# A change to a kernel

A Trainium2 kernel in Tile. Each change is traced through the code before it is run; then its result is given, and at the end why.

## The inputs

From the reference program:

~~~python
D_MODEL = 1024
BATCH = 1
SEQ = 512
DEPTH = 1
N_META = 16
CHUNK = 128
ROPE_BASE = 10000.0
EPS = 1e-6
MLA_HEADS = 8
MLA_Q_LORA = 384
MLA_KV_LORA = 256
MLA_NOPE = 64
MLA_ROPE = 32
MLA_V = 64
MLA_QK = MLA_NOPE + MLA_ROPE
RET_HEADS = 8
RET_DK = 64
RET_DV = 128
PEER_HEADS = 8
PEER_NKEYS = 128
PEER_EXPERTS = PEER_NKEYS * PEER_NKEYS
PEER_DQ = 128
PEER_TOPK = 16
PEER_BLOCK = 256
IN_SIZES = (MLA_Q_LORA, MLA_KV_LORA, MLA_ROPE, RET_HEADS * RET_DK, RET_HEADS * RET_DK,
            RET_HEADS * RET_DV, RET_HEADS * RET_DV, D_MODEL, D_MODEL)
IN_WIDTH = sum(IN_SIZES)
POOL_WINDOWS = (2, 4, 8, 16)
POOL_GROUPS = len(POOL_WINDOWS)
POOL_WIDTH = D_MODEL // 2
POOL_GW = POOL_WIDTH // POOL_GROUPS
N_HEADS = 16
HEAD_DIM = 64
N_KV_GROUPS = 2
HPG = N_HEADS // N_KV_GROUPS
NSA_WIDTH = N_HEADS * HEAD_DIM
KV_WIDTH = N_KV_GROUPS * HEAD_DIM
CMP_LEN = 32
CMP_STRIDE = 16
CMP_HIDDEN = 256
SEL_BLOCK = 64
N_SEL = 16
WINDOW = 512
Q_BLOCK = 64
SEL_BONUS = 1e4
NEG_INF = -1e30
def setup_inputs(seed=0):
    out = dict(first_inputs(seed))
    for name, value in second_inputs(seed + 1).items():
        if name != "x":
            out[name + "_2"] = value
    return out
def setup_inputs(seed=0):
    import zlib
    import numpy as np
    out = dict(_drawn_inputs(seed))
    spreads = {}
    factors = {'g_q_lora': 7.112,
     'g_kv_lora': 6.195,
     'g_qk_q': 7.521,
     'g_qk_k': 6.839,
     'g_ret_gn': 24.659,
     'pe_k_2': 57.013,
     'pe_v_2': 36.078,
     'g_ffn': 7.332,
     'norm_mix_2': 7.263,
     'pool_scale_2': 4.249,
     'w_ck1_2': 5.246,
     'w_ck2_2': 5.031,
     'norm_mlp_2': 3.056}
    for name, (base, spread) in spreads.items():
        noise = np.random.default_rng([zlib.crc32(name.encode()), seed]).standard_normal(out[name].shape)
        drawn = base * np.exp(spread * noise) if base else spread * noise
        out[name] = __import__('jax').numpy.asarray(drawn.astype(out[name].dtype))
    for name, factor in factors.items():
        out[name] = (out[name] * factor).astype(out[name].dtype)
    return out
~~~

## The kernel

This version passes the check below. Parts that the changes do not touch are left out, as marked.

~~~python
import math
from contextlib import ExitStack
import numpy as np
import concourse.bass as bass
import concourse.tile as tile
from concourse import mybir
F32 = mybir.dt.float32
F32R = mybir.dt.float32r
U32 = mybir.dt.uint32
I32 = mybir.dt.int32
AF = mybir.ActivationFunctionType
OP = mybir.AluOpType
AX = mybir.AxisListType
P = 128
T = 512
M = 16
L = T + M
NT = T // P
D = 1024
KD = D // P
EPS = 1e-6
NEG = -1e30
GT = 3
TD = 3 * P
TB = 16
NTB = TD // TB
SLOT = 8 * L
def _chunks(w, width):
    k, n = w.shape
    a = w.reshape(k // P, P, n // width, width).transpose(2, 1, 0, 3)
    return np.ascontiguousarray(a).reshape(n // width, P, (k // P) * width)
def _cols(v):
    return np.ascontiguousarray(np.asarray(v).reshape(-1, P).T)
def _rope_tab(pos, half, base=10000.0):
    inv = (np.float32(base) ** (-np.arange(half, dtype=np.float32) / np.float32(half))).astype(np.float32)
    ang = pos.astype(np.float32)[:, None] * inv[None, :]
    return np.cos(ang).astype(np.float32), np.sin(ang).astype(np.float32)
def _constants():
    f = np.float32
    ident = np.eye(P, dtype=f)
# ... lines 41 to 83 left out
C_ID, C_MASK, C_TRI, C_ONE, C_IOTA, C_INV, C_END = 0, 128, 640, 768, 772, 900, 1220
K_INV, K_CMP = 0, 64
# ... lines 86 to 140 left out
G_MIX, G_QL, G_KVL, G_FFN, G_MIX2, G_MLP2, G_FIN, G_POOL = 0, 8, 11, 13, 21, 29, 37, 45
def build(tc, A, OUT, tap=None):
    nc = tc.nc
    es = ExitStack()
    V, S, G, TE = nc.vector, nc.scalar, nc.gpsimd, nc.tensor
    if tap is None:
        tap = lambda *a: None
    def pool(name, bufs=1, stack=es, **kw):
        if kw.get("space") != bass.MemoryType.DRAM:
            kw["reuse_waits"] = "tile"
        return stack.enter_context(tc.tile_pool(name=name, bufs=bufs, **kw))
    cp = pool("cst")
    dp = pool("dram", space=bass.MemoryType.DRAM)
    banks = {}
    def psum(tag, n, stack):
        banks[tag] = (pool("psum" + tag, stack=stack, space=bass.MemoryType.PSUM), n)
    def bank(tag, name):
        p, n = banks[tag]
        return p.tile([P, 512], F32, name=name, tag=tag, bufs=n)
    def mmps(name="mm"):
        return bank("mm", name)
    def tpps(name="tp"):
        return bank("tp", name)
    cst = cp.tile([P, C_IOTA], F32, name="cstt")
    nc.sync.dma_start(cst, A["cst"][:, :C_IOTA])
    gcol = cp.tile([P, 49], F32, name="gcolt")
    nc.sync.dma_start(gcol, A["gcol"])
    eps = cp.tile([P, 1], F32, name="epst")
    V.memset(eps, EPS)
    ident = cst[:, C_ID:C_ID + P]
    ones = cst[:, C_ONE:C_ONE + 1]
    flip = [0]
    def split(src, hi, lo, lo_eng=None):
        S.copy(hi, src)
        (lo_eng or V).tensor_tensor(lo, src, hi.bitcast(F32), op=OP.subtract)
    wts = {}
    def weight_pool(stack, words=2048, tag="w", bufs=2):
        wts[tag] = (pool("wts" + tag, stack=stack), words, bufs)
    def weights(ap, n, lo_pool=3, tag="w"):
        wp, words, bufs = wts[tag]
        raw = wp.tile([P, words], F32, name=tag + "r", bufs=bufs)
        nc.sync.dma_start(raw[:, :n], ap)
        hi = wp.tile([P, words], F32R, name=tag + "h", bufs=2)
        lo = wp.tile([P, words], F32R, name=tag + "l", bufs=2)
        flip[0] += 1
        if isinstance(lo_pool, int):
            lo_pool = V if flip[0] % lo_pool else G
        split(raw[:, :n], hi[:, :n], lo[:, :n], lo_pool)
        return hi, lo
    def kview(pair, kt, width):
        return tuple([t[:, k * width:(k + 1) * width] for k in range(kt)] for t in pair)
    def wfm(name, c, kt=KD, width=P, c0=0):
        n = kt * width
        return kview(weights(A[name][c][:, c0:c0 + n], n, 2), kt, width)
    def mm3(out, l, r, first, last):
        (lh, ll), (rh, rl) = l, r
        TE.matmul(out, lh, rh, start=first, stop=False)
        TE.matmul(out, lh, rl, start=False, stop=False)
        TE.matmul(out, ll, rh, start=False, stop=last)
    def fm(out, w, act, c0, t0, n, kt=KD):
        for i, (a, b) in enumerate(((0, 0), (0, 1), (1, 0))):
            for k in range(kt):
                TE.matmul(out, w[a][k][:, c0:c0 + P], act[b][k][:, t0:t0 + n],
                          start=i == 0 and k == 0, stop=i == 2 and k == kt - 1)
    def tm(out, w, act, c0, n, t0, m, kt=KD):
        for i, (a, b) in enumerate(((0, 0), (1, 0), (0, 1))):
            for k in range(kt):
                TE.matmul(out, act[a][k][:, t0:t0 + m], w[b][k][:, c0:c0 + n],
                          start=i == 0 and k == 0, stop=i == 2 and k == kt - 1)
    def toks(n):
        return [(t, t * P, min(P, n - t * P)) for t in range((n + P - 1) // P)]
    def rstd_cols(sqs, n, width, out):
        ps = tpps(name="ssq")
        for t, t0, m in toks(n):
            for k, s in enumerate(sqs):
                TE.matmul(ps[:m, t:t + 1], s[:, t0:t0 + m], ones, start=k == 0, stop=k == len(sqs) - 1)
        for a, b, m in ((0, NT, P),) + (((NT, NT + 1, M),) if n > T else ()):
            S.activation(out[:m, a:b], ps[:m, a:b], AF.Sqrt, scale=1.0 / width, bias=eps[:m])
            V.reciprocal(out[:m, a:b], out[:m, a:b])
    def ks(t):
        return [t[:, k] for k in range(t.shape[1])]
    class Squares:
        def __init__(self, tp, n):
            self.tp, self.n, self.acc = tp, n, None
        def add(self, x, eng=None):
            q = two(self.tp, "sq")[:, :self.n]
            S.activation(q, x, AF.Square)
            if self.acc is None:
                self.acc = q
            else:
                (eng or G).tensor_tensor(self.acc, self.acc, q, op=OP.add)
        def row(self):
            n = self.n
            col = cp.tile([P, 8], F32, name="ncol", bufs=2)
            rstd_cols([self.acc], n, D, col)
            row = two(self.tp, "row")
            ps = tpps(name="nb")
            for t, t0, m in toks(T):
                TE.matmul(ps[:, t0:t0 + m], col[:m, t:t + 1].to_broadcast([m, P]), ident, start=True, stop=True)
            S.copy(row[:, :T], ps)
            if n > T:
                ps = tpps(name="nb")
                TE.matmul(ps[:, :M], col[:M, NT:NT + 1].to_broadcast([M, P]), ident[:M, :M], start=True, stop=True)
                S.copy(row[:, T:n], ps[:, :M])
            return row[:, :n]
    def norm_fm(src, sqs, g0, put):
        row = sqs.row()
        for k in range(KD):
            xn = two(sqs.tp, "xn")[:, :sqs.n]
            V.scalar_tensor_tensor(xn, src[k][:, :sqs.n], gcol[:, g0 + k:g0 + k + 1], row, op0=OP.mult, op1=OP.mult)
            put(k, xn)
    def put_split(hi, lo):
        def f(k, x):
            split(x, hi[k], lo[k], G if k % 3 == 2 else V)
        return f
    def rope_op(dst, src, c, sn, sp, shape, tp, add=None):
        m, h, w = shape
        hf = w // 2
        a = tp.tile([P, max(h, 4) * w if h > 1 else w], F32, name=f"ropea{h}", bufs=2)
        b = tp.tile([P, max(h, 4) * w if h > 1 else w], F32, name=f"ropeb{h}", bufs=2)
        a = a[:m, :h * w].rearrange("p (h d) -> p h d", h=h)
        b = b[:m, :h * w].rearrange("p (h d) -> p h d", h=h)
        if len(c) == 1:
            V.tensor_tensor(a, src, c[0], op=OP.mult)
        else:
            V.tensor_tensor(a[:, :, :hf], src[:, :, :hf], c[0], op=OP.mult)
            V.tensor_tensor(a[:, :, hf:], src[:, :, hf:], c[1], op=OP.mult)
        V.tensor_tensor(b[:, :, :hf], src[:, :, hf:], sn, op=OP.mult)
        V.tensor_tensor(b[:, :, hf:], src[:, :, :hf], sp, op=OP.mult)
        (add or G).tensor_tensor(dst, a, b, op=OP.add)
    def rope_tab(rope, off, w, m, h):
        hf = w // 2
        c = rope[:m, off:off + w][:, None, :].to_broadcast([m, h, w])
        sn = rope[:m, off + w:off + w + hf][:, None, :].to_broadcast([m, h, hf])
        sp = rope[:m, off + w + hf:off + 2 * w][:, None, :].to_broadcast([m, h, hf])
        return (c,), sn, sp
    def big(pool_, name, dt=F32, words=SLOT):
        return pool_.tile([P, words], dt, name=name, tag="s")
    def two(tp, name="t2", dt=F32):
        return tp.tile([P, L], dt, name=name, tag="t2")
    xp = pool("xhalf")
    def halves(name, tag, dt=F32):
        h = [xp.tile([P, 4, L], dt, name=name, tag=tag, bufs=2) for _ in range(2)]
        return h, [h[k // 4][:, k % 4] for k in range(KD)]
    hd = dp.tile([KD, P, T], F32, name="hd")
# ... lines 286 to 292 left out
    sp_ = pool("slots", bufs=10, stack=st)
    t2 = pool("mtwo", bufs=7, stack=st)
    sm_ = pool("msmall", stack=st)
    stm = ExitStack()
    tp = pool("mtmp", stack=stm)
    def half_slot(name, dt=F32):
        return sp_.tile([P, 4, L], dt, name=name, tag="h")
    def flat(t, n):
        return t.rearrange("p k t -> p (k t)")[:, :n]
    def mtwo(name="m2"):
        return tp.tile([P, L], F32, name=name, tag="m2", bufs=7)
    tap("norm1")
    src = A["hT"].rearrange("p (k t) -> p k t", k=KD)
    _, h1 = halves("h1", "xa")
    sqs = Squares(t2, L)
    for k in range(KD):
        nc.sync.dma_start(h1[k], src[:, k])
        sqs.add(h1[k], V if k % 2 else G)
    hn = (ks(hp.tile([P, KD, L], F32R, name="hnh")), halves("hnl", "xb", F32R)[1])
    rope = tp.tile([P, 320], F32, name="ropet")
    nc.sync.dma_start(rope, A["rope"][:, :320])
    gqk = tp.tile([P, 192], F32, name="gqkt")
    nc.sync.dma_start(gqk, A["gqk"].to_broadcast([P, 192]))
    norm_fm(h1, sqs, G_MIX, put_split(*hn))
    tap("latent")
    PIECES = ((0, L // 2), (L // 2, L))
    def latent(c, wname, kt, g0, n, pieces, rst):
        sq = []
        for k in range(kt):
            w = wfm(wname, k)
            s = mtwo()
            for a, b in pieces:
                ps = mmps()
                fm(ps[:, :b - a], w, hn, 0, a, b - a)
                g = gcol[:, g0 + k:g0 + k + 1]
                S.activation(c[0][k][:, a:b], ps[:, :b - a], AF.Copy, scale=g)
                V.scalar_tensor_tensor(c[1][k][:, a:b], ps[:, :b - a], g, c[0][k][:, a:b].bitcast(F32),
                                       op0=OP.mult, op1=OP.subtract)
                S.activation(s[:, a:b], ps[:, :b - a], AF.Square)
            sq.append(s)
        rstd_cols(sq, n, kt * P, rst)
        return c
    rq = tp.tile([P, 8], F32, name="rq")
    rkv = tp.tile([P, 8], F32, name="rkv")
    cq = latent(tuple(ks(half_slot(n, F32R)) for n in ("cqh", "cql")), "w_cq", 3, G_QL, T, ((0, T),), rq)
    c = ks(half_slot("ckv", F32R))
    ckv = latent((c[:2], c[2:]), "w_ckv", 2, G_KVL, L, PIECES, rkv)
    wkp = wfm("w_kpe", 0, width=32)
    kpe = tp.tile([P, 5, 32], F32, name="kpe")
    ssp = tp.tile([P, 8], F32, name="ssp")
    x = mtwo()
    for a, b in PIECES:
        ps = mmps()
        for k in range(KD):
            mm3(ps[:32, :b - a], (wkp[0][k], wkp[1][k]), (hn[0][k][:, a:b], hn[1][k][:, a:b]), k == 0, k == KD - 1)
        S.copy(x[:32, a:b], ps[:32, :b - a])
    pt = tpps(name="kpp")
    for t, t0, m in toks(L):
        TE.transpose(pt[:m, t * 32:(t + 1) * 32], x[:32, t0:t0 + m], ident[:32, :32])
    for t0, t1, m in ((0, NT, P), (NT, NT + 1, M)):
        h = t1 - t0
        pv = pt[:m, t0 * 32:t1 * 32].rearrange("p (t d) -> p t d", t=h)
        x = mtwo()
        xv = [x[:m, b * P:b * P + h * 32].rearrange("p (t d) -> p t d", t=h) for b in range(2)]
        S.activation(xv[0], pv, AF.Square)
        V.tensor_reduce(ssp[:m, t0:t1], xv[0], axis=AX.X, op=OP.add)
        V.tensor_tensor(xv[1], pv, gqk[:m, None, 160:192].to_broadcast([m, h, 32]), op=OP.mult)
# ... lines 360 to 362 left out
    ssq = tp.tile([P, NT, 8], F32, name="ssqq")
    sc = tp.tile([P, NT, 8], F32, name="scq")
    r2 = tp.tile([P, NT], F32, name="r2")
    V.tensor_tensor(r2, rq[:, :NT], rq[:, :NT], op=OP.mult)
    vm = tp.tile([P, 512], F32, name="vm")
    G.memset(vm, 0.0)
    qT, kT = [], []
    def mla_q(c):
# ... lines 371 to 373 left out
        for t, t0, m in toks(T):
# ... lines 375 to 383 left out
            x = tp.tile([P, 4, 32], F32, name="qx", bufs=2)
# ... lines 385 to 392 left out
        S.activation(z, z, AF.Sqrt, scale=1.0 / 96, bias=eps)
# ... lines 394 to 396 left out
    def mla_kv(c, va):
        w = wfm("w_ukv", c, 2, 512)
        kT.append(half_slot("kT"))
        for t, t0, m in toks(L):
# ... lines 401 to 414 left out
            rk = tp.tile([P, 4], F32, name="rk", bufs=2)[:m]
# ... lines 416 to 434 left out
    ktm = half_slot("rkt")[:, :, :T]
    def fm_pieces(w, pieces):
        x = two(t2)
        for a, b in pieces:
            ps = mmps()
            fm(ps[:, :b - a], w, hn, 0, a, b - a)
            S.copy(x[:, a:b], ps[:, :b - a])
        return x
    def ret_rope(x, j, n):
        C, Sn, xs = two(t2), two(t2), two(t2)
        nc.sync.dma_start(C[:, :n], A["ret"][j][:, :n])
        nc.sync.dma_start(Sn[:, :n], A["ret"][j][:, L:L + n])
        for b in range(4):
            nc.scalar.dma_start(xs[b * 32:b * 32 + 32, :n], x[(b ^ 1) * 32:(b ^ 1) * 32 + 32, :n])
        V.tensor_tensor(C[:, :n], x[:, :n], C[:, :n], op=OP.mult)
        V.tensor_tensor(xs[:, :n], xs[:, :n], Sn[:, :n], op=OP.mult)
        return C, xs
    def ret_k(j):
        r, xs = ret_rope(fm_pieces(wfm("w_rk", j), PIECES), j, L)
        G.tensor_tensor(kf[:, j], r, xs, op=OP.add)
        pt = mmps()
        for t, t0, m in ((0, 0, P), (1, P, P), (2, 2 * P, P), (3, T, M)):
            TE.transpose(pt[:m, t * P:(t + 1) * P], kf[:, j, t0:t0 + m], ident)
        V.tensor_copy(ktm[:, :3, j * P:(j + 1) * P], pt[:, :3 * P].rearrange("p (t c) -> p t c", t=3))
        V.tensor_copy(ktm[:M, 3, j * P:(j + 1) * P], pt[:M, 3 * P:])
    def ret_q(j):
        r, xs = ret_rope(fm_pieces(wfm("w_rq", j), ((0, T),)), 4 + j, T)
        for b in range(2):
            h = slice(b * 64, b * 64 + 64)
            (V if b else G).tensor_tensor(qz[2 * j + b][h, :T], r[h, :T], xs[h, :T], op=OP.add)
# ... lines 465 to 475 left out
    for j in range(2):
        pms.append(tp.tile([P, 8, M], F32, name=f"pm{j}"))
# ... lines 478 to 481 left out
    def mla_attend(i, c):
        n, t0 = (i + 1) * P, i * P
        mx = tp.tile([P, 3, 4], F32, name="mx", bufs=2)
        sm = tp.tile([P, 4], F32, name="sm", bufs=2)
# ... lines 486 to 515 left out
        pt = tpps()
        TE.transpose(pt[:, :P], pm.rearrange("p h k -> p (h k)"), ident)
        pT = tp.tile([P, T], F32, name="pT", bufs=2)
# ... lines 519 to 522 left out
        for j in range(i + 1):
# ... lines 524 to 526 left out
            pT = tp.tile([P, T], F32, name="pT", bufs=2)
# ... lines 528 to 541 left out
    def state():
        return sm_.tile([P, 4, P], F32, name="wst", bufs=2)
    wst = state()
    for h in range(8):
        x = fm_pieces(wfm("w_rv", h), PIECES)
        pt = tpps()
# ... lines 548 to 552 left out
        pt = tpps()
        TE.transpose(pt[:M, :P], x[:, T:L], ident)
        vmt = sm_.tile([M, P], F32, name="vmt", bufs=2)
# ... lines 556 to 564 left out
    ggn = sm_.tile([P, 8], F32, name="ggn")
    nc.sync.dma_start(ggn, A["ggn"])
    V.tensor_scalar(ggn, ggn, 0.5, None, op0=OP.mult)
    yrh = [half_slot("yrh", F32R) for _ in range(2)]
    yrl = yp_.tile([P, KD, T], F32R, name="yrl")
    yr = ([x for h in yrh for x in ks(h[:, :, :T])], ks(yrl))
    def ret_chunk(t):
        nonlocal wst
        t0 = t * P
        for jj in range(2):
# ... lines 575 to 578 left out
            sT = yp_.tile([P, 4, P], F32, name="sT", bufs=2)
# ... lines 580 to 587 left out
            st6 = sm_.tile([P, 4, 6], F32, name="st6", bufs=2)
            mv = sm_.tile([P, 4, 2], F32, name="mv", bufs=2)
# ... lines 590 to 592 left out
            rs = sm_.tile([P, 2, 4], F32, name="rs", bufs=2)
# ... lines 594 to 596 left out
            y = yp_.tile([P, 4, P], F32, name="ry", bufs=2)
# ... lines 598 to 607 left out
            z = yp_.tile([P, 4, P], F32, name="yz", bufs=2)
            V.tensor_tensor(z, pt.rearrange("p (h t) -> p h t", h=4), gg[jj][:, :, t0:t0 + P], op=OP.mult)
            split(z, yrh[jj][:, :, t0:t0 + P], yrl[:, 4 * jj:4 * jj + 4, t0:t0 + P], G)
        if t + 1 < NT:
            po = bank("o", "kv")
            for h in range(8):
                b = h % 2 * 64
                TE.matmul(po[b:b + 64, h // 2 * P:(h // 2 + 1) * P], ktm[:, t, h * 64:(h + 1) * 64],
                          rv[t // 2][:, t % 2, h * P:(h + 1) * P], start=True, stop=True)
            w = state()
            V.tensor_tensor(w, po.rearrange("p (j e) -> p j e", j=4), wst, op=OP.add)
            wst = w
    for h in range(8):
        w = wfm("w_rg", h)
        ps = mmps()
        fm(ps, w, hn, 0, 0, T)
        th, z = two(t2), two(t2)
        S.activation(th[:, :T], ps, AF.Tanh, scale=0.5)
        S.activation(z[:, :T], ps, AF.Copy, scale=ggn[:, h:h + 1])
        V.scalar_tensor_tensor(gg[h // 4][:, h % 4, :T], th[:, :T], 1.0, z[:, :T], op0=OP.add, op1=OP.mult)
    for t in range(NT):
        ret_chunk(t)
    tap("merge1")
    def gate(name, c):
        w = wfm(name, c)
        ps = mmps()
        fm(ps, w, hn, 0, 0, T)
        x = two(t2)[:, :T]
        S.activation(x, ps, AF.Tanh, scale=0.5)
        return x
    def gated(name, c, act, kt, x):
        w = wfm(name, c, kt)
        ps = mmps()
        fm(ps, w, act, 0, 0, T, kt)
        V.scalar_tensor_tensor(x, x, 1.0, ps, op0=OP.add, op1=OP.mult)
    def merged(a, b, mg, d):
        G.tensor_tensor(a, a, b, op=OP.add)
        S.activation(mg[0][d], a, AF.Copy, scale=0.5)
        V.scalar_tensor_tensor(mg[1][d], a, 0.5, mg[0][d].bitcast(F32), op0=OP.mult, op1=OP.subtract)
    mg = tuple([x for _ in range(2) for x in ks(half_slot(n, F32R)[:, :, :T])] for n in ("mgh", "mgl"))
    for c in range(KD):
        x = gate("w_za", c)
        gated("w_mla", c, oT, 4, x)
        y = gate("w_zr", c)
        gated("w_ret", c, yr, KD, y)
        merged(x, y, mg, c)
    sty.close()
    _, h1 = halves("h1", "xa")
    for k in range(KD):
        nc.sync.dma_start(h1[k][:, :T], src[:, k, :T])
    qst = ExitStack()
    qp = pool("ntwo", bufs=7, stack=qst, side="right")
    sqs = Squares(qp, T)
    for k in range(KD):
        w = wfm("w_mix", k)
        ps = mmps()
        fm(ps, w, mg, 0, 0, T)
        V.tensor_tensor(h1[k][:, :T], ps, h1[k][:, :T], op=OP.add)
        sqs.add(h1[k][:, :T], V if k == KD - 1 else G)
        nc.sync.dma_start(hd[k], h1[k][:, :T])
    st.close()
    tap("pnorm")
    st = ExitStack()
    psum("pu", 2, st)
    sts = ExitStack()
    psum("mm", 4, sts)
    psum("tp", 2, sts)
    tp = pool("ptmp", stack=st)
    weight_pool(st, 1024, "u")
    xg = tp.tile([P, D], F32, name="xg", tag="xg")
    xs = tuple([x[:, :T] for x in halves("xf", tag, F32R)[1]] for tag in ("xb", "xa"))
    def put(k, x):
        split(x, xs[0][k], xs[1][k], G if k % 3 == 2 else V)
        pt = tpps()
        TE.transpose(pt[:, :P], x[:, GT * P:(GT + 1) * P], ident)
        S.copy(xg[:, k * P:(k + 1) * P], pt[:, :P])
    norm_fm(h1, sqs, G_FFN, put)
    qst.close()
    stn = ExitStack()
    tn = pool("ntmp2", stack=stn)
    iota = tp.tile([P, P], F32, name="iota")
    nc.sync.dma_start(iota, A["cst"][:, C_IOTA:C_INV])
    tap("pq")
    keys = tn.tile([P, 2, P], F32, name="keyst")
    G.memset(keys, 0.0)
    for b in range(2):
        nc.sync.dma_start(keys[b * 64:b * 64 + 64, b], A["keys"][b * 64:b * 64 + 64])
    pq = tn.tile([P, 8, T], F32, name="pq")
    def queries(j):
        w = kview(weights(A["w_pq"][j], KD * P, tag="u"), KD, P)
        ps = mmps()
        fm(ps, w, xs, 0, 0, T)
        S.copy(pq[:, j], ps)
    def top16(vals, idx, src, scratch):
        V.max(vals[:, 0:8], src)
        V.max_index(idx[:, 0:8], vals[:, 0:8], src)
        V.match_replace(scratch, vals[:, 0:8], src, -3e38)
        V.max(vals[:, 8:16], scratch)
        V.max_index(idx[:, 8:16], vals[:, 8:16], scratch)
    AHEAD = 42
    acts, done_u = {}, []
    def front(e):
        u = kview(weights(A["u_T"][e], D, G, "u"), KD, P)
        ps = bank("pu", "pu")
        fm(ps[:, :TD], u, xs, 0, 0, TD)
        acts[e] = tp.tile([P, TD], F32, name="act", bufs=AHEAD + 2)
        S.activation(acts[e], ps[:, :TD], AF.Gelu)
        done_u.append(e)
    ag = tp.tile([P, 128], F32, name="ag")
    yg = []
    def gather(src, k):
        r = tg.tile([P, D], F32, name="row", bufs=4)
        G.indirect_dma_start(out=r, out_offset=None, in_=src,
                             in_offset=bass.IndirectOffsetOnAxis(ap=eg[:, k:k + 1], axis=0))
        return r
    def g_u(k):
        r = gather(A["u_rows"], k)
        V.scalar_tensor_tensor(r, r, 1.0, xg, op0=OP.mult, op1=OP.mult, accum_out=ag[:, k:k + 1])
        if k == 127:
            S.activation(ag, ag, AF.Gelu)
            V.tensor_tensor(ag, ag, gg, op=OP.mult)
    def g_v(k):
        r = gather(A["v_rows"], k)
        if k == 0:
            yg.append(tp.tile([P, D], F32, name="yg", tag="xg"))
            V.tensor_scalar(yg[0], r, ag[:, 0:1], None, op0=OP.mult)
        else:
            V.scalar_tensor_tensor(yg[0], r, ag[:, k:k + 1], yg[0], op0=OP.mult, op1=OP.add)
    tap("topk")
    gd = dp.tile([NTB, P, P * TB], F32, name="gates")
    eg = tp.tile([P, 128], I32, name="eg")
    gg = tp.tile([P, 128], F32, name="gg")
    tops, picks = {}, {}
    def topkeys(t, heads):
        if t not in tops:
            tops[t] = (tn.tile([P, 2, 8, 16], F32, name="tval", bufs=2), tn.tile([P, 2, 8, 16], U32, name="tidx", bufs=2))
        val, idx = tops[t]
        for h0 in heads[::2]:
            ps = mmps()
            for h in (h0, h0 + 1):
                TE.matmul(ps[:, (h - h0) * 256:(h - h0 + 1) * 256], pq[:, h, t * P:(t + 1) * P],
                          keys.rearrange("p b k -> p (b k)"), start=True, stop=True)
            for h in (h0, h0 + 1):
                for b in range(2):
                    sc_ = tn.tile([P, P], F32, name="tscr", tag="tscr", bufs=2)
                    j = 2 * (h - h0) + b
                    top16(val[:, b, h], idx[:, b, h], ps[:, j * P:(j + 1) * P], sc_)
                    yield
    def topk(t):
        val, idx = tops[t]
        cand = tn.tile([P, 8, 80], F32, name="cand", bufs=1)
# ... lines 759 to 763 left out
        sel = tn.tile([P, 8, 16], F32, name="sel", bufs=1)
        pos = tn.tile([P, 8, 16], U32, name="pos", bufs=1)
        for h in range(8):
            sc_ = tn.tile([P, P], F32, name="tscr", tag="tscr", bufs=2)
            top16(sel[:, h], pos[:, h], cand[:, h], sc_[:, :80])
            yield
        gate = tn.tile([P, 8, 16], F32, name="gate", bufs=1)
        V.tensor_tensor(gate, sel, sel[:, :, 0:1].to_broadcast([P, 8, 16]), op=OP.subtract)
        S.activation(gate, gate, AF.Exp)
        gs = tn.tile([P, 8], F32, name="gs", bufs=1)
        V.tensor_reduce(gs, gate, axis=AX.X, op=OP.add)
# ... lines 775 to 778 left out
        row = tn.tile([P, 128], U32, name="prow", tag="tscr", bufs=2)
        col = tn.tile([P, 128], U32, name="pcol", tag="tscr", bufs=2)
        V.tensor_single_scalar(row, pu, 3, op=OP.logical_shift_right)
        V.tensor_single_scalar(col, pu, 7, op=OP.bitwise_and)
        af = tn.tile([P, 128], F32, name="af", bufs=1)
        bf = tn.tile([P, 128], F32, name="bf", bufs=1)
        x = tn.tile([P, 128], F32, name="rk1", bufs=1)
        V.scalar_tensor_tensor(x, row, 9.0, col, op0=OP.is_equal, op1=OP.mult)
        V.tensor_scalar(af, row, 1.0, 0.0, op0=OP.subtract, op1=OP.max)
        V.tensor_tensor(af, af, x, op=OP.add)
        V.tensor_scalar(bf, row, 1.0, 8.0, op0=OP.is_equal, op1=OP.mult)
        V.tensor_tensor(x, col, x, op=OP.subtract)
        V.tensor_tensor(bf, bf, x, op=OP.add)
        yield
        idf = tn.tile([P, 2, 128], F32, name="idf", bufs=1)
        V.tensor_copy(idf, idx.rearrange("p b h j -> p b (h j)"))
        ef = tn.tile([P, 2, 128], F32, name="ef", bufs=1)
        for b, rk_ in ((0, af), (1, bf)):
            iv = idf[:, b].rearrange("p (h r) -> p h r", h=8)
            for c in range(2):
                r_ = rk_[:, 64 * c:64 * c + 64, None]
                oh = tn.tile([P, 64, 16], F32, name="oh", bufs=2)
# ... lines 801 to 807 left out
                yield
        if t == GT:
            V.scalar_tensor_tensor(ef[:, 0], ef[:, 0], float(P), ef[:, 1], op0=OP.mult, op1=OP.add)
            V.tensor_copy(eg, ef[:, 0])
            V.tensor_copy(gg, gate.rearrange("p h j -> p (h j)"))
            return
        pt = tpps()
        TE.transpose(pt[:, 0:P], ef[:, 0], ident)
        TE.transpose(pt[:, P:2 * P], ef[:, 1], ident)
        TE.transpose(pt[:, 2 * P:3 * P], gate.rearrange("p h j -> p (h j)"), ident)
        eT = tn.tile([P, 3, P], F32, name="eT", bufs=2)
        V.tensor_copy(eT, pt[:, :3 * P].rearrange("p (a t) -> p a t", a=3))
        picks[t] = eT
    def spread(t):
        NPL = (0, 0, 2)[t]
        t0, eT = t * P, picks[t]
        for b0 in range(0, P, TB):
            stg = tn.tile([P, P, TB], F32, name="stg", bufs=2)
            for q0 in range(0, TB, 4):
                a1 = tn.tile([P, 2, 4, P], F32, name="oh12", bufs=4)
# ... lines 828 to 832 left out
                for q in range(NPL, 4):
                    S.activation(a1[:, 1, q], a1[:, 1, q], AF.Copy, scale=eT[:, 2, b0 + q0 + q:b0 + q0 + q + 1])
                ps = mmps()
                for q in range(4):
                    TE.matmul(ps[:, q * P:(q + 1) * P], a1[:, 1, q], a1[:, 0, q], start=True, stop=True)
                S.copy(stg[:, :, q0:q0 + 4], ps.rearrange("p (q e) -> p e q", q=4))
                yield
            nc.sync.dma_start(gd[(t0 + b0) // TB], stg.rearrange("p e t -> p (e t)"))
    order = (0, 1, 2, GT)
    for c in range(2):
        for j in range(4):
            queries(4 * c + j)
        for _ in topkeys(0, range(4 * c, 4 * c + 4)):
            pass
    def chain(*g):
        for x in g:
            yield from x
    PACE, LEAD = 5.2, 10
    steps = [0]
    def step():
        steps[0] += 1
        while len(done_u) < AHEAD and len(done_u) * PACE < steps[0] + LEAD:
            front(len(done_u))
    def beside(a, na, b, nb):
        j = 0
        for i, _ in enumerate(a):
            step()
            while j * na < (i + 1) * nb:
                j += 1
                if next(b, b) is not b:
                    step()
        for _ in b:
            step()
    beside(topk(0), 23, topkeys(1, range(8)), 16)
    for t in range(3):
        beside(spread(t), 32, chain(topk(t + 1), topkeys(t + 2, range(8)) if t < 2 else iter(())), 39 if t < 2 else 40)
    tap("eg", eg), tap("gg", gg)
    tap("ahead")
    todo = [(g_u, k) for k in range(128)] + [(g_v, k) for k in range(128)]
    while len(done_u) < AHEAD:
        front(len(done_u))
    stn.close()
    sts.close()
    tap("dense")
    weight_pool(st, 1024, "v")
    tg = pool("gtmp", stack=st)
    psum("py", 6, st)
    py = [bank("py", f"py{j}") for j in range(6)]
    NE = 8
    def back(e):
        v = weights(A["v_rows"][e * P:(e + 1) * P], D, V, "v")
        if e % NE == 0:
            back.g = tg.tile([P, NTB, NE * TB], F32, name="gin", bufs=2)
# ... lines 886 to 889 left out
        ah = tg.tile([P, TD], F32R, name="ah", bufs=2)
        al = tg.tile([P, TD], F32R, name="al", bufs=2)
        split(a, ah, al)
        for i, (x, w) in enumerate(((ah, v[0]), (ah, v[1]), (al, v[0]))):
            for t in range(3):
                for d in range(2):
                    TE.matmul(py[2 * t + d], x[:, t * P:(t + 1) * P], w[:, d * 512:(d + 1) * 512],
                              start=e == 0 and i == 0, stop=e == P - 1 and i == 2)
    ngather, G0 = len(todo), 12
    with tc.manual_schedule(engines={mybir.EngineType.Pool}):
        for e in range(P):
            u1 = AHEAD + (e + 1) * (P - AHEAD) // P
            while len(done_u) < u1:
                front(len(done_u))
            back(e)
            while len(todo) > min(ngather, (P - 1 - e) * ngather // (P - G0)):
                f, k = todo.pop(0)
                f(k)
    tap("pback")
    hh, h1 = halves("h2", "xb")
    for k in range(KD):
        nc.sync.dma_start(h1[k][:, :T], hd[k])
    for t in range(NT):
        for d in range(2):
            if t == GT:
                yv = yg[0][:, d * 512:(d + 1) * 512]
            else:
                yv = tp.tile([P, 512], F32, name="ysb", bufs=1)
                (S.copy if d else V.tensor_copy)(yv, py[2 * t + d])
            pt = bank("pu", "pt")
            for j in range(4):
                TE.transpose(pt[:, j * P:(j + 1) * P], yv[:, j * P:(j + 1) * P], ident)
            hv = hh[d][:, :, t * P:(t + 1) * P]
            V.tensor_tensor(hv, pt.rearrange("p (k t) -> p k t", k=4), hv, op=OP.add)
    st.close()
    qst = ExitStack()
    qp = pool("ntwo", bufs=4, stack=qst, side="right")
    sqs = Squares(qp, T)
    for k in range(KD):
        sqs.add(h1[k][:, :T], V if k % 2 else G)
    tap("n2")
    st = ExitStack()
    psum("mm", 2, st)
    psum("s", 3, st)
    psum("tp", 2, st)
    psum("o", 1, st)
    weight_pool(st, D)
    hp = pool("hslot", stack=st)
    sp_ = pool("slots2", bufs=6, stack=st)
    t2 = pool("atwo", bufs=5, stack=st)
    kp = pool("keys2", stack=st)
    cst2 = kp.tile([P, C_END - C_INV], F32, name="cst2")
    nc.sync.dma_start(cst2, A["cst"][:, C_INV:])
    gts = kp.tile([P, NT, 48], F32, name="gts")
    K0, KC, KS, KW = 0, P, P + 32, P + 32 + T
    stk = ExitStack()
    def half_slot(name, dt=F32):
        return sp_.tile([P, 4, T], dt, name=name, tag="h")
    hn = (ks(hp.tile([P, KD, T], F32R, name="h2h")), [x[:, :T] for x in halves("h2l", "xa", F32R)[1]])
    norm_fm(h1, sqs, G_MIX2, put_split(*hn))
    qst.close()
    tap("kv2")
    rt2 = kp.tile([P, 2, T], F32, name="rt2")
    nc.sync.dma_start(rt2, A["rope2"].rearrange("p (a t) -> p a t", a=2))
    KH = kp.tile([P, 2, KW + T], F32R, name="KH")
    KL = kp.tile([P, 2, KW + T], F32R, name="KL")
    vt = kp.tile([P, NT, 2, 2, 64], F32, name="vt")
    vcb = kp.tile([P, 2, 2, P], F32, name="vcb")
    kt = pool("keytmp", stack=stk)
    def rope_fm(ps):
        x, xs, r = two(t2), two(t2), two(t2)
        S.copy(x[:, :T], ps)
        for b in range(4):
            nc.scalar.dma_start(xs[b * 32:b * 32 + 32, :T], x[(b ^ 1) * 32:(b ^ 1) * 32 + 32, :T])
        V.tensor_tensor(r[:, :T], ps, rt2[:, 0], op=OP.mult)
        V.tensor_tensor(xs[:, :T], xs[:, :T], rt2[:, 1], op=OP.mult)
        G.tensor_tensor(r[:, :T], r[:, :T], xs[:, :T], op=OP.add)
        return r[:, :T]
    xx = sp_.tile([P, 2, 16, 64], F32, name="xx", tag="h")
    G.memset(xx, 0.0)
    rcmp = kt.tile([P, 128], F32, name="rcmp")
    nc.sync.dma_start(rcmp, A["rope"][:, 320:])
    pe = kt.tile([P, 64], F32, name="pet")
    nc.sync.dma_start(pe, A["pe"])
    w2 = kt.tile([P, 256], F32, name="w2")
    nc.sync.dma_start(w2, A["w_c2"])
    w1 = []
    for x in range(2):
        w = wfm("w_kvc", x)
        ps = mmps()
# ... lines 980 to 989 left out
        for hf in range(2):
            w = sp_.tile([P, 8, 256], F32, name="wc1", tag="h")
# ... lines 992 to 995 left out
        ps = mmps()
# ... lines 997 to 1006 left out
        ps = mmps()
# ... lines 1008 to 1010 left out
        pt = tpps()
# ... lines 1012 to 1017 left out
    ps = mmps()
# ... lines 1019 to 1022 left out
    V.tensor_scalar(x, x, 1.0, 0.5, op0=OP.add, op1=OP.mult)
    pt = tpps()
# ... lines 1025 to 1028 left out
    ps = bank("s", "hid")
# ... lines 1030 to 1034 left out
    pt = tpps()
# ... lines 1036 to 1044 left out
    kd = kt.tile([64, 2, 64], F32, name="kd")
    rope_op(kd[:, 0:1], pc[:64, None, :64], *rope_tab(rcmp, 0, 64, 64, 1), (64, 1, 64), kt)
    V.tensor_copy(kd[:, 1], kd[:, 0])
    pt = tpps()
# ... lines 1049 to 1055 left out
    SC = 64.0 ** -0.5
# ... lines 1057 to 1061 left out
    def queries(g):
        Q = [half_slot("q2", F32R) for _ in range(2)]
        for c in range(4):
            w = wfm("w_q", 4 * g + c)
            ps = mmps()
            fm(ps, w, hn, 0, 0, T)
            r = rope_fm(ps)
            for b in range(2):
                q = Q[c // 2][:, 2 * (c % 2) + b]
                x, y = slice(b * 64, b * 64 + 64), slice(64 - b * 64, 128 - b * 64)
                S.copy(q[x], r[x])
                V.tensor_tensor(q[y], r[x], q[x].bitcast(F32), op=OP.subtract)
        return Q
    def attend(i, g, c, Q, yh, yl):
        n, t0 = (i + 1) * P, i * P
        cs = ap_.tile([P, 4, 32], F32, name="cs", bufs=2)
        mx = ap_.tile([P, 4, 2, 2], F32, name="mx2", bufs=2)
        sm = ap_.tile([P, 3, 4], F32, name="sm2", bufs=2)
        mc = ap_.tile([P, 4], F32, name="mc", bufs=2)
# ... lines 1081 to 1083 left out
        def score(out, a, k0, m):
            q = Q[c][:, a, t0:t0 + P]
            TE.matmul(out, q, KH[:, g, k0:k0 + m], start=True, stop=False)
            TE.matmul(out, q, KL[:, g, k0:k0 + m], start=False, stop=True)
# ... lines 1088 to 1093 left out
        for a in range(4):
# ... lines 1095 to 1109 left out
            for br in range(2):
                s = ap_.tile([P, T], F32, name="s2", bufs=8)
# ... lines 1112 to 1119 left out
        V.tensor_reduce(mc, cs, axis=AX.X, op=OP.max)
        G.tensor_tensor(cs, cs, mc[:, :, None].to_broadcast([P, 4, 32]), op=OP.subtract)
        S.activation(cs, cs, AF.Exp, scale=SC)
# ... lines 1123 to 1137 left out
        pt = tpps()
        TE.transpose(pt[:, :P], cs.rearrange("p a k -> p (a k)"), ident)
        pT = ap_.tile([P, T], F32, name="pT", bufs=4)
# ... lines 1141 to 1143 left out
        for br in range(2):
            for j in range(i + 1):
# ... lines 1146 to 1148 left out
                pT = ap_.tile([P, T], F32, name="pT", bufs=4)
# ... lines 1150 to 1156 left out
    for g in range(2):
        tap("q2")
        Q = queries(g)
# ... lines 1160 to 1165 left out
        ysl[1].extend(ks(yl))
    tap("pool2")
    wpl = two(t2)
    nc.sync.dma_start(wpl[:, :512], A["w_pool"])
    yps = hp.tile([P, KD, T], F32R, name="yps")
    yp = (ks(yps[:, :4]), ks(yps[:, 4:]))
    for g in range(4):
        w = wfm("w_u", g)
        ps = mmps()
        fm(ps, w, hn, 0, 0, T)
        u = two(t2)[:, :T]
        S.copy(u, ps)
        cur = u
        for e in range(g + 1):
            sft = 1 << e
            nx = two(t2)[:, :T]
            G.tensor_copy(nx[:, :sft], cur[:, :sft])
            V.tensor_tensor(nx[:, sft:], cur[:, sft:], cur[:, :T - sft], op=OP.add)
            cur = nx
        d = two(t2)[:, :T]
        V.scalar_tensor_tensor(d[:, 16:], cur[:, 16:], 1.0 / (2 << g), u[:, 16:], op0=OP.mult, op1=OP.subtract)
        V.tensor_tensor(d[:, :16], cur[:, :16], cst2[:, K_INV + 16 * g:K_INV + 16 * g + 16], op=OP.mult)
        V.tensor_tensor(d[:, :16], d[:, :16], u[:, :16], op=OP.subtract)
        ps = mmps()
        TE.matmul(ps, wpl[:, g * P:(g + 1) * P], d, start=True, stop=True)
        gg_ = gcol[:, G_POOL + g:G_POOL + g + 1]
        S.activation(yp[0][g], ps, AF.Copy, scale=gg_)
        V.scalar_tensor_tensor(yp[1][g], ps, gg_, yp[0][g].bitcast(F32), op0=OP.mult, op1=OP.subtract)
    tap("merge2")
    sta.close()
    qst = ExitStack()
    qp = pool("ntwo", bufs=4, stack=qst, side="right")
    mgp = pool("merged", stack=st, side="right")
    mg = (ks(mgp.tile([P, KD, T], F32R, name="m2h")), ks(half_slot("m2l", F32R)) + ks(half_slot("m2l", F32R)))
    for c in range(KD):
        x = gate("w_gm", c)
        gated("w_pp", c, yp, 4, x)
        y = gate("w_gm", KD + c)
        gated("w_pn", c, ysl, KD, y)
        merged(x, y, mg, c)
    sqs = Squares(qp, T)
    for k in range(KD):
        w = wfm("w_out2", k)
        ps = mmps()
        fm(ps, w, mg, 0, 0, T)
        V.tensor_tensor(h1[k][:, :T], ps, h1[k][:, :T], op=OP.add)
        sqs.add(h1[k][:, :T], V if k == KD - 1 else G)
    st.close()
    tap("ff")
    st = ExitStack()
    psum("mm", 6, st)
    psum("tp", 2, st)
    weight_pool(st)
    sp_ = pool("slots3", bufs=5, stack=st)
    def slot(name, dt=F32):
        return big(sp_, name, dt, KD * T).rearrange("p (k t) -> p k t", k=KD)
    t2 = pool("ftwo", bufs=5, stack=st)
    hn = (ks(slot("h3h", F32R)), [x[:, :T] for x in halves("h3l", "xa", F32R)[1]])
    norm_fm(h1, sqs, G_MLP2, put_split(*hn))
    sqs = Squares(qp, T)
    for b in range(4):
        f = tuple(ks(slot(n, F32R)) for n in ("fh", "fl"))
        for c in range(4):
            w = kview(weights(A["w_f1"][4 * b + c], KD * 256), KD, 256)
            for j in range(2):
                ps = mmps()
                fm(ps, w, hn, j * P, 0, T)
                r = two(t2)[:, :T]
                S.activation(r, ps, AF.Relu)
                V.tensor_tensor(r, r, r, op=OP.mult)
                split(r, f[0][2 * c + j], f[1][2 * c + j])
        for c in range(4):
            w = kview(weights(A["w_f2"][4 * b + c], KD * 256), KD, 256)
            for j in range(2):
                ps = mmps()
                fm(ps, w, f, j * P, 0, T)
                k = 2 * c + j
                V.tensor_tensor(h1[k][:, :T], ps, h1[k][:, :T], op=OP.add)
                if b == 3:
                    sqs.add(h1[k][:, :T], V if k == KD - 1 else G)
    tap("fin")
    outv = OUT.rearrange("p (k t) -> p k t", k=KD)
    def put_out(k, x):
        nc.sync.dma_start(outv[:, k], x)
    norm_fm(h1, sqs, G_FIN, put_out)
    qst.close()
    st.close()
    es.close()
def kernel(**inputs):
    import concourse.bacc as _bacc
    import concourse.tile as _tile
    from concourse import mybir as _mybir
    from concourse.bass_utils import run_bass_kernel_spmd as _run
    nc = _bacc.Bacc("TRN2", target_bir_lowering=False, num_devices=1)
    arrays, aps = {}, {}
    for name, a in _layout(inputs).items():
        arrays[f"in_{name}_dram"] = a
        aps[name] = nc.dram_tensor(f"in_{name}_dram", a.shape, _mybir.dt.from_np(a.dtype), kind="ExternalInput").ap()
    out = nc.dram_tensor("out_0_dram", (P, KD * T), F32, kind="ExternalOutput").ap()
# ... lines 1265 to 1270 left out
~~~

## The check

Each version is built for the chip and then run in the instruction-level simulator with its race detector on. The run must end, and the outputs must be finite and agree with the reference within bounds. A version can fail by a data race, a semaphore race, a deadlock, NaN or inf, wrong values, a read of memory that it has not written, or a refusal by the build. The simulator fills memory that was never written with NaN and refuses most reads of bytes that still belong to an earlier tile. Tile gives a tile its slot at its first write; tiles of one tag take their slots in the order in which the code first writes them, while other ready work may be reordered; a deadlock over slots is found when the kernel is built.

## Change 1, to the kernel above

~~~diff
--- before.py
+++ after.py
@@ -209,50 +209,81 @@
                           start=i == 0 and k == 0, stop=i == 2 and k == kt - 1)
     def toks(n):
         return [(t, t * P, min(P, n - t * P)) for t in range((n + P - 1) // P)]
-    def rstd_cols(sqs, n, width, out):
+    def rstd_cols(sqs, n, width, out, first=0):
         ps = tpps(name="ssq")
-        for t, t0, m in toks(n):
+        tiles = [x for x in toks(n) if x[1] >= first]
+        for t, t0, m in tiles:
             for k, s in enumerate(sqs):
                 TE.matmul(ps[:m, t:t + 1], s[:, t0:t0 + m], ones, start=k == 0, stop=k == len(sqs) - 1)
-        for a, b, m in ((0, NT, P),) + (((NT, NT + 1, M),) if n > T else ()):
+        for a, b, m in ((tiles[0][0], min(tiles[-1][0] + 1, NT), P),) + (((NT, NT + 1, M),) if n > T else ()):
             S.activation(out[:m, a:b], ps[:m, a:b], AF.Sqrt, scale=1.0 / width, bias=eps[:m])
             V.reciprocal(out[:m, a:b], out[:m, a:b])
     def ks(t):
         return [t[:, k] for k in range(t.shape[1])]
+    HALVES = ((0, T // 2), (T // 2, T))
     class Squares:
         def __init__(self, tp, n):
-            self.tp, self.n, self.acc = tp, n, None
-        def add(self, x, eng=None):
-            q = two(self.tp, "sq")[:, :self.n]
-            S.activation(q, x, AF.Square)
-            if self.acc is None:
-                self.acc = q
+            self.tp, self.n, self.q, self.last = tp, n, [], None
+            self.col = cp.tile([P, 8], F32, name="ncol", bufs=2)
+            self.rows = None
+        def add(self, x, eng=None, a=0, b=None, last=False):
+            b = b or self.n
+            if a == 0 and (last or not self.q):
+                self.q.append(two(self.tp, "sq"))
+            if last or len(self.q) == 1 and self.rows is None:
+                q = self.q[-1]
+                self.rows = b
             else:
-                (eng or G).tensor_tensor(self.acc, self.acc, q, op=OP.add)
-        def row(self):
-            n = self.n
-            col = cp.tile([P, 8], F32, name="ncol", bufs=2)
-            rstd_cols([self.acc], n, D, col)
-            row = two(self.tp, "row")
+                q = two(self.tp, "sq")
+            S.activation(q[:, a:b], x[:, a:b], AF.Square)
+            if q is not self.q[-1]:
+                (eng or G).tensor_tensor(self.q[0][:, a:b], self.q[0][:, a:b], q[:, a:b], op=OP.add)
+        def row(self, out, a, b):
+            rstd_cols(self.q, b, D, self.col, a)
             ps = tpps(name="nb")
-            for t, t0, m in toks(T):
-                TE.matmul(ps[:, t0:t0 + m], col[:m, t:t + 1].to_broadcast([m, P]), ident, start=True, stop=True)
-            S.copy(row[:, :T], ps)
-            if n > T:
+            for t, t0, m in toks(min(b, T)):
+                if t0 >= a:
+                    TE.matmul(ps[:, t0:t0 + m], self.col[:m, t:t + 1].to_broadcast([m, P]), ident, start=True, stop=True)
+            S.copy(out[:, a:min(b, T)], ps[:, a:min(b, T)])
+            if b > T:
                 ps = tpps(name="nb")
-                TE.matmul(ps[:, :M], col[:M, NT:NT + 1].to_broadcast([M, P]), ident[:M, :M], start=True, stop=True)
-                S.copy(row[:, T:n], ps[:, :M])
-            return row[:, :n]
-    def norm_fm(src, sqs, g0, put):
-        row = sqs.row()
-        for k in range(KD):
-            xn = two(sqs.tp, "xn")[:, :sqs.n]
-            V.scalar_tensor_tensor(xn, src[k][:, :sqs.n], gcol[:, g0 + k:g0 + k + 1], row, op0=OP.mult, op1=OP.mult)
-            put(k, xn)
+                TE.matmul(ps[:, :M], self.col[:M, NT:NT + 1].to_broadcast([M, P]), ident[:M, :M], start=True, stop=True)
+                S.copy(out[:, T:b], ps[:, :M])
+    def norm_fm(src, sqs, g0, put, pieces=HALVES):
+        row = two(sqs.tp, "row")
+        for a, b in pieces:
+            sqs.row(row, a, b)
+            for k in range(KD):
+                xn = two(sqs.tp, "xn")
+                V.scalar_tensor_tensor(xn[:, a:b], src[k][:, a:b], gcol[:, g0 + k:g0 + k + 1], row[:, a:b],
+                                       op0=OP.mult, op1=OP.mult)
+                put(k, xn, a, b)
     def put_split(hi, lo):
-        def f(k, x):
-            split(x, hi[k], lo[k], G if k % 3 == 2 else V)
+        def f(k, x, a, b):
+            split(x[:, a:b], hi[k][:, a:b], lo[k][:, a:b], G if k % 3 == 2 else V)
         return f
+    def by_halves(jobs):
+        def run(act):
+            ps = [mmps() for _ in jobs]
+            for a, b in HALVES:
+                for p, (w, c0, done) in zip(ps, jobs):
+                    fm(p[:, a:b], w, act, c0, a, b - a)
+                    done(p, a, b)
+        return run
+    def residual(get, act, sqs):
+        def done(k):
+            def f(ps, a, b):
+                V.tensor_tensor(h1[k][:, a:b], ps[:, a:b], h1[k][:, a:b], op=OP.add)
+                if sqs:
+                    sqs.add(h1[k], V if k > KD - 3 else G, a, b, k == KD - 1)
+            return f
+        for k in range(KD - 2 if sqs else KD):
+            w, c0 = get(k)
+            ps = mmps()
+            fm(ps, w, act, c0, 0, T)
+            done(k)(ps, 0, T)
+        if sqs:
+            by_halves([(*get(k), done(k)) for k in (KD - 2, KD - 1)])(act)
     def rope_op(dst, src, c, sn, sp, shape, tp, add=None):
         m, h, w = shape
         hf = w // 2
@@ -313,7 +344,7 @@
     nc.sync.dma_start(rope, A["rope"][:, :320])
     gqk = tp.tile([P, 192], F32, name="gqkt")
     nc.sync.dma_start(gqk, A["gqk"].to_broadcast([P, 192]))
-    norm_fm(h1, sqs, G_MIX, put_split(*hn))
+    norm_fm(h1, sqs, G_MIX, put_split(*hn), ((0, L),))
     tap("latent")
     PIECES = ((0, L // 2), (L // 2, L))
     def latent(c, wname, kt, g0, n, pieces, rst):
@@ -658,12 +689,8 @@
     qst = ExitStack()
     qp = pool("ntwo", bufs=7, stack=qst, side="right")
     sqs = Squares(qp, T)
+    residual(lambda k: (wfm("w_mix", k), 0), mg, sqs)
     for k in range(KD):
-        w = wfm("w_mix", k)
-        ps = mmps()
-        fm(ps, w, mg, 0, 0, T)
-        V.tensor_tensor(h1[k][:, :T], ps, h1[k][:, :T], op=OP.add)
-        sqs.add(h1[k][:, :T], V if k == KD - 1 else G)
         nc.sync.dma_start(hd[k], h1[k][:, :T])
     st.close()
     tap("pnorm")
@@ -676,11 +703,12 @@
     weight_pool(st, 1024, "u")
     xg = tp.tile([P, D], F32, name="xg", tag="xg")
     xs = tuple([x[:, :T] for x in halves("xf", tag, F32R)[1]] for tag in ("xb", "xa"))
-    def put(k, x):
-        split(x, xs[0][k], xs[1][k], G if k % 3 == 2 else V)
-        pt = tpps()
-        TE.transpose(pt[:, :P], x[:, GT * P:(GT + 1) * P], ident)
-        S.copy(xg[:, k * P:(k + 1) * P], pt[:, :P])
+    def put(k, x, a, b):
+        split(x[:, a:b], xs[0][k][:, a:b], xs[1][k][:, a:b], G if k % 3 == 2 else V)
+        if a <= GT * P < b:
+            pt = tpps()
+            TE.transpose(pt[:, :P], x[:, GT * P:(GT + 1) * P], ident)
+            S.copy(xg[:, k * P:(k + 1) * P], pt[:, :P])
     norm_fm(h1, sqs, G_FFN, put)
     qst.close()
     stn = ExitStack()
@@ -693,11 +721,11 @@
     for b in range(2):
         nc.sync.dma_start(keys[b * 64:b * 64 + 64, b], A["keys"][b * 64:b * 64 + 64])
     pq = tn.tile([P, 8, T], F32, name="pq")
-    def queries(j):
-        w = kview(weights(A["w_pq"][j], KD * P, tag="u"), KD, P)
-        ps = mmps()
-        fm(ps, w, xs, 0, 0, T)
-        S.copy(pq[:, j], ps)
+    def queries(*js):
+        def done(j):
+            return lambda ps, a, b: S.copy(pq[:, j, a:b], ps[:, a:b])
+        jobs = [(kview(weights(A["w_pq"][j], KD * P, tag="u"), KD, P), 0, done(j)) for j in js]
+        by_halves(jobs)(xs)
     def top16(vals, idx, src, scratch):
         V.max(vals[:, 0:8], src)
         V.max_index(idx[:, 0:8], vals[:, 0:8], src)
@@ -840,8 +868,8 @@
             nc.sync.dma_start(gd[(t0 + b0) // TB], stg.rearrange("p e t -> p (e t)"))
     order = (0, 1, 2, GT)
     for c in range(2):
-        for j in range(4):
-            queries(4 * c + j)
+        for j in range(0, 4, 2):
+            queries(4 * c + j, 4 * c + j + 1)
         for _ in topkeys(0, range(4 * c, 4 * c + 4)):
             pass
     def chain(*g):
@@ -926,7 +954,7 @@
     qp = pool("ntwo", bufs=4, stack=qst, side="right")
     sqs = Squares(qp, T)
     for k in range(KD):
-        sqs.add(h1[k][:, :T], V if k % 2 else G)
+        sqs.add(h1[k], V if k % 2 else G, last=k == KD - 1)
     tap("n2")
     st = ExitStack()
     psum("mm", 2, st)
@@ -1204,12 +1232,7 @@
         gated("w_pn", c, ysl, KD, y)
         merged(x, y, mg, c)
     sqs = Squares(qp, T)
-    for k in range(KD):
-        w = wfm("w_out2", k)
-        ps = mmps()
-        fm(ps, w, mg, 0, 0, T)
-        V.tensor_tensor(h1[k][:, :T], ps, h1[k][:, :T], op=OP.add)
-        sqs.add(h1[k][:, :T], V if k == KD - 1 else G)
+    residual(lambda k: (wfm("w_out2", k), 0), mg, sqs)
     st.close()
     tap("ff")
     st = ExitStack()
@@ -1223,30 +1246,34 @@
     hn = (ks(slot("h3h", F32R)), [x[:, :T] for x in halves("h3l", "xa", F32R)[1]])
     norm_fm(h1, sqs, G_MLP2, put_split(*hn))
     sqs = Squares(qp, T)
+    def f1_done(f, i):
+        def g(ps, a, b):
+            r = two(t2)
+            S.activation(r[:, a:b], ps[:, a:b], AF.Relu)
+            V.tensor_tensor(r[:, a:b], r[:, a:b], r[:, a:b], op=OP.mult)
+            split(r[:, a:b], f[0][i][:, a:b], f[1][i][:, a:b])
+        return g
     for b in range(4):
         f = tuple(ks(slot(n, F32R)) for n in ("fh", "fl"))
         for c in range(4):
             w = kview(weights(A["w_f1"][4 * b + c], KD * 256), KD, 256)
-            for j in range(2):
-                ps = mmps()
-                fm(ps, w, hn, j * P, 0, T)
-                r = two(t2)[:, :T]
-                S.activation(r, ps, AF.Relu)
-                V.tensor_tensor(r, r, r, op=OP.mult)
-                split(r, f[0][2 * c + j], f[1][2 * c + j])
-        for c in range(4):
-            w = kview(weights(A["w_f2"][4 * b + c], KD * 256), KD, 256)
-            for j in range(2):
-                ps = mmps()
-                fm(ps, w, f, j * P, 0, T)
-                k = 2 * c + j
-                V.tensor_tensor(h1[k][:, :T], ps, h1[k][:, :T], op=OP.add)
-                if b == 3:
-                    sqs.add(h1[k][:, :T], V if k == KD - 1 else G)
+            if b == c == 0:
+                by_halves([(w, j * P, f1_done(f, j)) for j in range(2)])(hn)
+            else:
+                for j in range(2):
+                    ps = mmps()
+                    fm(ps, w, hn, j * P, 0, T)
+                    f1_done(f, 2 * c + j)(ps, 0, T)
+        w2 = {}
+        def get(k):
+            if k % 2 == 0:
+                w2[0] = kview(weights(A["w_f2"][4 * b + k // 2], KD * 256), KD, 256)
+            return w2[0], k % 2 * P
+        residual(get, f, sqs if b == 3 else None)
     tap("fin")
     outv = OUT.rearrange("p (k t) -> p k t", k=KD)
-    def put_out(k, x):
-        nc.sync.dma_start(outv[:, k], x)
+    def put_out(k, x, a, b):
+        nc.sync.dma_start(outv[:, k, a:b], x[:, a:b])
     norm_fm(h1, sqs, G_FIN, put_out)
     qst.close()
     st.close()
~~~

### Trace

1. Inventory, in diff order.
- `rstd_cols` gains `first`; it filters token tiles and the column range of `ps` (tag tp) and `out`.
- `Squares` holds a list `q` (tag t2), `col` (tag ncol, 2 bufs) and `rows`. `row(out, a, b)` fills part of a row.
- `norm_fm` loops over `pieces`, by default `HALVES` = (0,256),(256,512). It makes an `xn` (tag t2) per k per piece.
- `put_split` takes a, b. `by_halves` and `residual` are new, using mm banks and the w/u weight tags.
- norm1 passes `((0, L),)`. The w_mix loop becomes `residual`, with the `hd` DMAs after it.
- pnorm `put` works by piece and transposes only when `a <= GT * P < b`. `queries` takes two js.
- The n2 squares pass `last`. w_out2, f1 and f2 go through the new helpers. `put_out` stores `outv[:, k, a:b]`.

2. `rstd_cols`. Norm1: n = 528, first = 0, five tiles, ranges (0,4,P) and (4,5,16), as before. Halves: (0,256) gives tiles 0,1 and columns 0:2; (256,512) gives tiles 2,3 and columns 2:4. The activation reads only columns just written in that `ps`. Each column's group ends before the next start clears the bank's bits; the Trainium skill's PSUM page says the clear leaves data alone.

3. Does `Squares.add` count anything twice? Norm1: k = 0 appends q0 and sets rows = 528; k = 1..7 take fresh tiles and add into q0. In `residual` with T: k = 0 creates q0, k = 1..5 add into it. The by-halves order is done(6)(0,256), done(7)(0,256), done(6)(256,512), done(7)(256,512). For 6 each call takes a new tile and adds its half into q0. For 7, a = 0 appends q7 and writes 0:256; the second call takes `self.q[-1]` and writes 256:512. Both halves of q0 and q7 are complete, and the matmul sums the two. The arithmetic holds.

4. `by_halves` banks. `p[:, 0:256]` completes its group, `done` reads it, then `p[:, 256:512]` starts in the same bank. The start clears bits but not data, and the first group is finished. Is the read ordered against the second write? Tile serializes two engines on one bank of a tensor. Weights for k = 6 and 7 live together: `hi` and `lo` have bufs=2, which suffices. In `queries` the raw, hi and lo tiles of tag u also have two slots, and mm has 4 banks there. The first phase's bank count is in a left-out line.

5. `h1` inside `residual` is the closure variable of `build`, so it names the current halves at each call. For w_mix that is `_, h1 = halves("h1", "xa")`. The `hd` DMAs follow the last in-place add of each k and read `h1`.

6. pnorm operands. With GT*P = 384, only piece (256,512) transposes, reading `x[:, 384:512]`, inside the written 256:512 of that `xn`. `xg` gets all eight column blocks. No unwritten bytes here.

7. pnorm slots. Who owns the destination slots? `xs = ... halves("xf", tag, F32R)[1]] for tag in ("xb", "xa")`. `halves` makes two tiles of `[P, 4, L]` with `bufs=2`. So `xs[1]` (lo) wants both xa slots, which the live source `h1` occupies: h1[0..3] in one, h1[4..7] in the other. The lo half-tile 0 can get its slot only after every reader of h1[0..3] is done, and half-tile 1 only after every reader of h1[4..7].

8. How did the version before satisfy that? One pass: xn0..xn3 plus the row are five t2 slots out of `qp` bufs=7 (the accumulator is released by the ssq matmuls). After xn3 all of h1[0..3] has been read, its slot frees, the four lo writes run, and the xn slots return. k = 4..7 repeat this. It closed.

9. After the change the readers are split. `for a, b in pieces: ... for k in range(KD): xn = two(sqs.tp, "xn")`. Piece 0 reads h1[k][:, 0:256] for k = 0..7; piece 1 reads h1[k][:, 256:512]. The last reader of h1[0..3] is therefore k = 3 of piece 1, the 12th xn.

10. Run the slots of `qp` (7, tag t2).
- Entering the norm: q0 and q7 are live; the row takes a third. Piece 0 xn0..xn3 take four more: 7 full.
- xn0 is read by `S.copy(hi, src)`, which can go into xb, and by the lo subtraction `tensor_tensor(lo, src, hi...)`, whose output has no xa slot. xn0 stays held, and so do xn1..xn3.
- Could q0 and q7 leave? Their last readers are piece 1's ssq matmuls, which need only q0, q7, `ones` and a tp bank. Issued early, they return two slots: xn4 and xn5 of piece 0 get them. Then the row and six xns fill all 7.
- xn6 needs a slot. None of xn0..xn5 can be released: 0..3 wait for lo half-tile 0, 4..5 for lo half-tile 1.

11. Can piece 1 jump ahead and free h1[0..3]? Its xn tiles carry the same tag, and first writes of one tag follow code order, so xn6 and xn7 of piece 0 and four of piece 1 must come first. That requires row + 8 + 4 = 13 slots; there are 7. The row stays live too, read by every later xn.

12. Any other release of the cycle? `xp` tag xa has `bufs=2`, both held by h1; `h1` is not reassigned until `hh, h1 = halves("h2", "xb")`, much later. `reuse_waits="tile"` is passed to the pool; its printed value suggests nothing smaller than a tile, and even so the slot-handing rule needs the owner's readers traced in piece 1. The cycle is: lo(k=0) waits for the xa slot; the xa slot waits for piece 1's reads of h1[0..3]; those wait for t2 slots; the t2 slots wait for lo(k).

13. Remaining places. The other halved norms avoid this: G_MIX2 has h1 in xb and lo in xa ("h2l"), with hi in its own tile; G_MLP2 is the same with "h3l"; G_FIN writes only DRAM. With bufs=4 there, q0, q7 and the row leave at least one xn slot, and each xn frees after its split or store. The f1 path uses `r[:, a:b]` only in written ranges. Norm1 runs one piece, with h1 in xa and lo in xb. No operand-legality problem appears in the new calls.

14. Weighing. The arithmetic, banks and ranges hold. The pnorm norm has a slot cycle on every schedule: 13 t2 slots required, 7 present. It depends on no timing, and slot deadlocks are found when the kernel is built, before any value is computed. The forecast is a deadlock.

Verdict before the run: it deadlocks (chance of passing: 4 in 100).

### Result

The version deadlocked.

~~~text
DeadlockException: Deadlock detected!
Tile xf_4829 (needed by I-4846, InstTensorTensor from kernel.py::175) is waiting for a slot of tag 'xa' of pool 'xhalf' (bufs=2); all of that tag's slots are held by h1_4448, h1_4449.
Tile xn_4867 (needed by I-4868, InstTensorScalarPtr from kernel.py::258) is waiting for a slot of tag 't2' of pool 'ntwo' (bufs=7); all of that tag's slots are held by row_4831, xn_4843, xn_4847, xn_4851, xn_4855, xn_4859, xn_4863.
Tile h2_16766 (needed by I-16768, InstDMACopy from kernel.py::939) is waiting for a slot of tag 'xb' of pool 'xhalf' (bufs=2); all of that tag's slots are held by xf_4827, xf_4828.
Tile ur_5241 (needed by I-5242, InstDMACopy from kernel.py::182) is waiting for a slot of tag 'ur' (without tag= or offset=, a tile's tag is its name) of pool 'wtsu' (bufs=2); all of that tag's slots are held by ur_5071, ur_5077.
Tile uh_5073 (needed by I-5075, InstTensorCopy from kernel.py::174) is waiting for a slot of tag 'uh' (without tag= or offset=, a tile's tag is its name) of pool 'wtsu' (bufs=2); all of that tag's slots are held by uh_4959, uh_4965.
If the tiles on a line above must be live at the same time, raise bufs= for their tag or give some of them another tag.
  line 1292, in kernel: with _tile.TileContext(nc) as tc:
~~~

## Trying a fix

Steps 9 to 12 found it: `xf_4829` is lo half-tile 0, waiting while `h1_4448` and `h1_4449` hold `xa`; `xn_4867` is xn6 of piece 0, facing `row_4831` and six xn tiles. The G_FFN call must finish each `h1` half-tile before the next, so it takes one piece.

~~~diff
--- before.py
+++ after.py
@@ -710,5 +710,5 @@
             TE.transpose(pt[:, :P], x[:, GT * P:(GT + 1) * P], ident)
             S.copy(xg[:, k * P:(k + 1) * P], pt[:, :P])
-    norm_fm(h1, sqs, G_FFN, put)
+    norm_fm(h1, sqs, G_FFN, put, ((0, T),))
     qst.close()
     stn = ExitStack()
~~~

The row and xn0 to xn3 need five of seven `t2` slots; even with q0 and q7 still held the total is exactly seven. The reads of h1[0..3] then end and free the first `xa` slot, and the second follows. `put` still transposes, since 0 <= 384 < 512. The halved residual, query, f1 and remaining norm paths stay. The main risk is a later slot or value fault that this deadlock hid, with the first phase's bank counts unprinted; none shows in the recount. Chance of passing: 88 in 100.

The patched version passed the check.

The pass confirms that one piece at the G_FFN call frees `xa` within seven `t2` slots, and that no second fault hid behind it; the version was not run on a chip. The patch cures the fault for the check. It gives up this norm's split. "Must finish" is too strong: 13 slots, space allowing, or `h1` in slots that neither `xs` half takes (neither `xa` nor `xb`) would also break the cycle.

## Why change 1 failed

The deciding rule, from the check's text, is that a tile takes its slot at its first write, in code order within a tag; the message shows the slots still held while their readers wait. Before the change each xn spanned the full width, so xn3 brought the last read of h1[0..3] with five slots in use.

On a chip. The build stops while the instructions are being ordered, so no program exists and nothing reaches a chip.

The trace in hindsight. Steps 7 to 11 decided it, and their counts hold. The message confirms step 10's assumption, since no `sq` tile is among the holders: q0 and q7 had left. It also settles step 12, where the reading of `reuse_waits="tile"` was a guess: it frees neither `xa` slot early. Step 4 left the first phase's bank count to an omitted line, and step 13 judged the later norms by reading; the patched version keeps both parts and passes.

To carry over. When a loop is split into an outer pass over column pieces and an inner pass over k, find the new last reader of each source tile. If the destination shares the source's tag, count the temporaries held until that reader against the `bufs` of their tag.
